# A change to a kernel

A Trainium2 kernel in raw Bass. Each change is traced through the code before it is run; then its result is given, and at the end why.

## The inputs

From the reference program:

~~~python
D_MODEL = 1024
BATCH = 1
SEQ = 256
DEPTH = 2
MEM_LEN = 256
N_EVEN = (DEPTH + 1) // 2
N_ODD = DEPTH // 2
MIX_WIDTH = D_MODEL
A_WIDTH = MIX_WIDTH // 2
A_CONV = 3
B_WIDTH = MIX_WIDTH - A_WIDTH
POOL_WINDOWS = (2, 4, 8, 16)
B_GROUP = B_WIDTH // len(POOL_WINDOWS)
IN_COLS = 3 * A_WIDTH + B_WIDTH
C_CONV = 31
XATTN_HEADS = 4
XATTN_HEAD_DIM = D_MODEL // XATTN_HEADS
D_FF = ((8 * D_MODEL // 3 + 255) // 256) * 256
N_EXPERTS = 8
TOP_K = 2
D_FF_EXPERT = 7 * D_MODEL // 2
EPS = 1e-6
DEPTH_2 = 1
CHUNK = 64
Q_BLOCK = 128
MEM_HEADS = 4
MEM_DIM = D_MODEL // MEM_HEADS
FOX_DIM = 64
FOX_W = D_MODEL // 4
FOX_HEADS = FOX_W // FOX_DIM
DIFF_QK_DIM = 32
DIFF_V_DIM = 2 * DIFF_QK_DIM
DIFF_W = D_MODEL // 4
DIFF_HEADS = DIFF_W // DIFF_V_DIM
HGRN_DIM = 128
HGRN_W = D_MODEL - FOX_W - DIFF_W
HGRN_HEADS = HGRN_W // HGRN_DIM
MIX_W = FOX_W + DIFF_W + HGRN_W
IN_SIZES = (FOX_W, FOX_W, FOX_W, FOX_HEADS, DIFF_W, DIFF_W, DIFF_W, HGRN_W, HGRN_W, HGRN_W, HGRN_W)
def setup_inputs(seed=0):
    out = dict(first_inputs(seed))
    for name, value in second_inputs(seed + 1).items():
        if name != "x":
            out[name + "_2"] = value
    return out
def setup_inputs(seed=0):
    import zlib
    import numpy as np
    out = dict(_drawn_inputs(seed))
    spreads = {}
    factors = {'xa_norm': 5.349,
     'lam_q2_2': 4.048,
     'lam_k2_2': 6.62,
     'diff_norm_g_2': 10.045,
     'hgrn_norm_g_2': 8.0,
     'fox_fb_2': 3.204,
     'lam_q1_2': 5.918,
     'lam_k1_2': 2.672}
    for name, (base, spread) in spreads.items():
        noise = np.random.default_rng([zlib.crc32(name.encode()), seed]).standard_normal(out[name].shape)
        drawn = base * np.exp(spread * noise) if base else spread * noise
        out[name] = jnp.asarray(drawn.astype(out[name].dtype))
    for name, factor in factors.items():
        out[name] = (out[name] * factor).astype(out[name].dtype)
    return out
~~~

## The kernel

This version passes the check below. Parts that the changes do not touch are left out, as marked.

~~~python
from contextlib import ExitStack
import numpy as np
import concourse.bass as bass
from concourse import mybir
F32 = mybir.dt.float32
F32R = mybir.dt.float32r
I32 = mybir.dt.int32
ALU = mybir.AluOpType
ACT = mybir.ActivationFunctionType
X = mybir.AxisListType.X
P = 128
T = 256
HALVES = T // P
D = 1024
# ... lines 15 to 67 left out
    return np.concatenate(parts, 1), resident
CONSTANTS, RESIDENT = constant_table()
VECTORS = [("ev_norm_mix", 8), ("ev_conv_a", 12), ("ev_pool_scale", 4), ("ev_norm_ffn", 8), ("od_norm_mix", 8),
           ("od_pw1_b", 16), ("od_dw_b", 8), ("od_ln_g", 8), ("od_ln_b", 8), ("od_norm_moe", 8),
           ("xa_norm", 16), ("xa_norm_mem", 16), ("od_dw_w", 248)]
VEC_AT = {}
for _name, _rows in VECTORS:
    VEC_AT[_name] = sum(r for _, r in VECTORS[:len(VEC_AT)])
VEC_TILES = -(-sum(r for _, r in VECTORS) // P)
VEC_ROWS = sum(r for _, r in VECTORS)
VEC_LOADS = sum((VEC_AT[n] + r - 1) // P - VEC_AT[n] // P + 1 for n, r in VECTORS)
UNITS = []
UNIT = {}
def _unit(name, weight, c0, n, columns, src, layer=0):
    UNIT[name] = len(UNITS)
    UNITS.append((weight, layer, c0, n, columns, src))
def _memory_units(tag, layer, wk, wv, v0):
    src = "memory" if tag == "B" else "x"
    for j in range(2):
        _unit(f"{tag}k{j}", wk, j * PANEL, PANEL, True, src, layer)
    for j in range(2):
        _unit(f"{tag}v{j}", wv, v0 + j * PANEL, PANEL, False, src, layer)
def _query_units(tag, layer, wq, wo):
    for j in range(2):
        _unit(f"{tag}q{j}", wq, j * PANEL, PANEL, True, "x", layer)
    for j in range(2):
        _unit(f"{tag}o{j}", wo, j * PANEL, PANEL, False, "attended", layer)
for _j, _n in enumerate(("h", "gb", "gc", "u")):
    _unit("in_" + _n, "ev_w_in", _j * PANEL, PANEL, True, "x")
_memory_units("A", 0, "xa_wkv", "xa_wkv", D)
for _j in range(2):
    _unit(f"mix{_j}", "ev_w_out", _j * PANEL, PANEL, False, "mixed")
_query_units("A", 0, "xa_wq", "xa_wo")
FFN_AT = len(UNITS)
for _j in range(2):
    _unit(f"gate{_j}", "od_pw1_w", D + _j * PANEL, PANEL, True, "x")
    _unit(f"value{_j}", "od_pw1_w", _j * PANEL, PANEL, True, "x")
_memory_units("B", 1, "xa_wkv", "xa_wkv", D)
for _j in range(2):
    _unit(f"pw2_{_j}", "od_pw2_w", _j * PANEL, PANEL, False, "conformed")
_query_units("B", 1, "xa_wq", "xa_wo")
MOE1_AT = len(UNITS)
_unit("fqk", "w_in_2", 0, 512, True, "x")
_unit("fv", "w_in_2", 512, 260, False, "x")
_unit("hf", "w_in_2", 2052, 512, False, "x")
_unit("dqk", "w_in_2", 772, 512, True, "x")
_unit("dv", "w_in_2", 1284, 256, False, "x")
_unit("hq", "w_in_2", 1540, 512, True, "x")
_unit("hi", "w_in_2", 2564, 512, False, "x")
_unit("hg", "w_in_2", 3076, 512, False, "x")
for _j in range(2):
    _unit(f"out{_j}", "w_out_2", _j * PANEL, PANEL, False, "mixers")
_memory_units("C", 0, "mem_wk_2", "mem_wv_2", 0)
_query_units("C", 0, "mem_wq_2", "mem_wo_2")
FFN_TURNS = D_FF // T
MOES = {
    1: dict(groups=8, members=1, chunks=7, slots=7, experts=8),
    2: dict(groups=4, members=4, chunks=1, slots=6, experts=16),
}
def stream(c):
    n = c["members"] * c["chunks"]
    order = [("gate", 0), ("up", 0)]
    for k in range(1, n):
        order += [("gate", k), ("up", k), ("down", k - 1)]
    order.append(("down", n - 1))
# ... lines 133 to 141 stand in the diff
ROWS_AT = 10
TOKEN = 4
FILLED = 5
UNFILLED = 1024.0
def ffn_half(kind, f):
    if kind == "gu":
        return 3 * f - 1 if f else 0
    return min(3 * f + 4, 3 * FFN_TURNS - 1)
def program(nc, ins, const_in, out):
    ctx = ExitStack()
    with ctx:
        def sb(name, shape, dt=F32):
            return ctx.enter_context(nc.sbuf_tensor(name, shape, dt))
        sems = {}
        def S(name):
            if name not in sems:
                sems[name] = ctx.enter_context(nc.semaphore(name))
            return sems[name]
        ring = sb("ring", [P, 7, HALF])
        w_high = sb("w_high", [P, SPLITS, HALF], F32R)
        w_low = sb("w_low", [P, SPLITS, HALF], F32R)
        parts = sb("parts", [P, 3 * KC * P], F32R)
        x_high, x_low = (parts[:, i * D:(i + 1) * D].rearrange("p (k t) -> p k t", t=P) for i in range(2))
        h_high, h_low = (parts[:, 2 * D + i * 512:2 * D + (i + 1) * 512].rearrange("p (k t) -> p k t", t=P) for i in range(2))
        const = sb("const", [P, RESIDENT])
        H = sb("H", [P, HALVES, D])
        XS = sb("XS", [P, HALVES, D])
        XT = ring[:, 6, :].rearrange("p (k t) -> p k t", t=T)
        XT_high = sb("XT_high", [P, KC, T], F32R)
        XT_low = parts[:, 0:KC * T].rearrange("p (k t) -> p k t", t=T)
        work = sb("work", [P, 12 * 1024])
        brow = sb("brow", [P, 2, D])
        cols = sb("cols", [P, VEC_TILES * P])
        small = sb("small", [P, 512])
        count = sb("count", [P, 2], I32)
        ps = ctx.enter_context(nc.psum_tensor("ps", [P, 8, 512], F32))
        def c_(name):
            a, n = CONST_COLS[name]
            if a >= RESIDENT:
                return ring[:, 6, a - RESIDENT:a - RESIDENT + n]
            return const[:, a:a + n]
        def w_(off, *shape):
            n = int(np.prod(shape))
            v = work[:, off:off + n]
            if len(shape) == 2:
                return v.rearrange("p (a b) -> p a b", b=shape[1])
            if len(shape) == 3:
                return v.rearrange("p (a b c) -> p a b c", b=shape[1], c=shape[2])
            return v
        small_top = [0]
        def sm(*shape):
            n = int(np.prod(shape))
            v = small[:, small_top[0]:small_top[0] + n]
            small_top[0] += n
            assert small_top[0] <= 512
            if len(shape) == 2:
                return v.rearrange("p (a b) -> p a b", b=shape[1])
            return v
        def vec(name, r=0):
            a = VEC_AT[name] + r
            return cols[:, a:a + 1]
        IDENT, ONES = c_("ident"), c_("ones")
        FQK, DQK, QH, KH = w_(0, 4, T), w_(1024, 4, T), w_(2048, 4, T), w_(3072, 4, T)
        KR, LF, HI, HG = w_(2048, 2, 512), w_(4096, 2, 512), w_(5120, 2, 512), w_(6144, 2, 512)
        FV, DV = w_(7168, 2, 256), w_(7680, 2, 256)
        MAPS = {n: (w_(at, 4, P), w_(at + 4 * P, 4, T)) for n, at in ((1, 8192), (2, 8192), (3, 9728))}
        MAPS_T = {n: (w_(at, 4, T), w_(at + 4 * T, 4, P)) for n, at in ((1, 9728), (2, 0))}
        ST, CR = w_(11264, 8, P), w_(8192, 4, P)
        PROB, PROBT, QT, KT, VM = w_(0, 2, 4, T), w_(2048, KC, T), w_(10240, KC, T), w_(6144, KC, T), w_(8192, HALVES, D)
        ssq, var, std, rstd, rstd16 = sm(2), sm(2), sm(2), sm(2), sm(2)
# ... lines 212 to 265 left out
        for u in range(len(UNITS) + 1):
# ... lines 267 to 298 left out
            first = T if u == 0 else 0
            panels.append(([((first, n - first), k_major(ins[weight], layer, c0 + first, n - first))],) + release)
# ... lines 301 to 356 left out
        def moe_sem(k, name):
            return S(f"moe{k}_{name}")
        @block.sync
        def _(sync):
# ... lines 361 to 371 left out
            def experts(k, source, panels_before):
# ... lines 373 to 375 left out
                sync.sem_inc(moe_sem(k, "split"), slots)
# ... lines 377 to 397 left out
            sync.dma_start(H[:, :, :], ins["x"][0].rearrange("(a p) d -> p a d", p=P)).then_inc(S("x_loaded"), 16)
# ... lines 399 to 421 left out
            for tc in range(2):
                sync.wait_ge(S("moe_done"), 2 + tc)
                sync.dma_start(out[0, tc * P:(tc + 1) * P, :], H[:, tc, :]).then_inc(S("x_loaded"), 16)
            sync.wait_ge(S("x_loaded"), 48)
        @block.gpsimd
        def _(pool):
# ... lines 428 to 439 left out
            def memory(turns, name):
                pool.wait_ge(S("turned"), 4 * turns)
                pool.dma_start(XS[:, :, :], ins[name][0].rearrange("(a p) d -> p a d", p=P)).then_inc(S("memory_loaded"), 16)
# ... lines 443 to 451 left out
            def expert_rows(k, source, ready, value, dst):
                if k == 2:
                    pool.wait_ge(S(ready), value)
                    pool.dma_start(row_store[k].rearrange("(a p) d -> p a d", p=P), source[:, :, :]).then_inc(S("rows_stored"), 16)
                    pool.wait_ge(S("xs_ready"), 7)
# ... lines 457 to 464 left out
                with pool.Fori(0, turns) as it:
                    pool.wait_ge(moe_sem(k, "outputs_by_act"), it + 1)
                    pool.sem_inc(S("rows_asked"), 1)
# ... lines 468 to 470 left out
                    pool.sem_inc(S("rows_asked"), 1)
# ... lines 472 to 474 left out
                pool.sem_inc(S("rows_asked"), 1)
# ... lines 476 to 493 left out
            fill_sums(1, H)
            row(0, ins["ln_in_g_2"].partition_broadcast(P))
            expert_rows(1, XS, "xs_ready", 4, H)
# ... lines 497 to 509 left out
            expert_rows(2, H, "h_ready", 6, XS)
        @block.tensor
        def _(pe):
            mm = nc.tensor.matmul
            seen = {"act": 0, "vector": 0}
            def project(name, first=False, halves=(0, 1), tcs=(0, 1)):
# ... lines 516 to 520 left out
                if u in split_at:
                    return project_parts(u, columns, n, pair, first, halves)
                wait_panel(pe, unit_panel[u])
                w = slot_kn(slot(unit_panel[u]))
                if columns:
                    for fb in range(n // P):
                        for kc in range(KC):
                            if first and fb == 0 and kc % 2 == 0:
# ... lines 529 to 539 left out
            def turn_half(half, src=H, shift=0):
# ... lines 541 to 554 left out
            def keep_busy(n, bank):
                for i in range(n):
                    nc.tensor.transpose(ps[:, bank, i % 4 * P:i % 4 * P + P], IDENT, IDENT)
# ... lines 558 to 588 left out
            def project_parts(u, columns, n, pair, first, halves):
                def columns_part(kc):
                    if first and kc % 2 == 0:
# ... lines 592 to 659 left out
            def memory_projections(tag, ready, value):
                turn(XS, ready, value, parts=(tag != "B"))
                if tag == "A":
                    evicted("in_gc")
                    keep_busy(20, 2 * (UNIT["Ak0"] % 2))
                for name in ("k0", "k1", "v0", "v1"):
                    project(tag + name, first=(name == "k0"), tcs=(0,) if tag + name == "Bv1" else (0, 1))
# ... lines 667 to 733 left out
            keep_busy(14, 1)
            turn(XS, "xs_ready", 1)
            keep_busy(24, 1)
            project("in_h", first=True)
# ... lines 738 to 744 left out
            memory_projections("A", "xs_ready", 2)
# ... lines 746 to 753 left out
            project("mix0", first=True)
# ... lines 755 to 794 left out
                wh, wl = ffn_parts("down", f)
                pe.wait_ge(S("ffn_hidden_split"), f + 1)
                for n in range(2):
                    for tc in range(2):
                        for fb in range(2):
                            if f == FFN_TURNS - 1 and (n, tc, fb) == (1, 1, 1):
                                pe.wait_ge(S("ffn_added"), 1)
                                turn_half(0)
                            t, o = slice(tc * P, (tc + 1) * P), fb * D + n * 512
                            last = product(ps[:, 4 + n * 2 + tc, :], (FH[:, fb, t], FL[:, fb, t]),
                                           (wh[:, o:o + 512], wl[:, o:o + 512]), start=(f == 0 and fb == 0),
                                           stop=(f == FFN_TURNS - 1 and fb == 1))
                    if f == FFN_TURNS - 1 and n == 0:
                        last.then_inc(S("sums_ready"), 1)
                last.then_inc(S("parts_read"), 1)
            hidden_ahead()
            turn_factor("ffn")
            for f in range(1, FFN_TURNS):
                hidden(f)
                down(f - 1)
            down(FFN_TURNS - 1)
            project_ahead("gate0", lambda: pe.wait_ge(S("ffn_added"), 2))
            turn_factor("gate")
            project("value0")
            project("gate1")
            project("value1")
            memory_projections("B", "xs_ready", 3)
            CO, SQ, HC = w_(2304, KC, T), w_(0, KC, T), w_(0, KC, T + CONV - 1)
            pe.wait_ge(S("glu"), 2)
            for b in range(TAPS_ON_PE):
                for k in range(CONV):
                    i = b * CONV + k
                    pe.wait_ge(S("diagonal_ready"), i + 1)
                    mm(ps[:, 4 + b, 0:T], w_(10240, DIAGONALS, P)[:, i % DIAGONALS, :], HC[:, KC - TAPS_ON_PE + b, k:k + T],
                       start=(k == 0), stop=(k == CONV - 1)).then_inc(S("diagonal_used"), 1)
            pe.wait_ge(S("features_by_vector"), 2)
            mm(ps[:, 6, 0:T], ONES, w_(4608, T), start=True, stop=False)
            pe.wait_ge(S("features_by_act"), 1)
            mm(ps[:, 6, 0:T], ONES, CO[:, 6, :], start=False, stop=False)
            mm(ps[:, 6, 0:T], ONES, CO[:, 7, :], start=False, stop=True).then_inc(S("sums_ready"), 1)
            keep_busy(16, 4)
            pe.wait_ge(S("features_by_act"), 2)
            for kc in range(KC):
                if kc == 4:
                    pe.wait_ge(S("features_by_vector"), 5)
                if kc == 6:
                    pe.wait_ge(S("features_by_act"), 3)
                last = mm(ps[:, 7, 0:T], ONES, SQ[:, kc, :], start=(kc == 0), stop=(kc == KC - 1))
            last.then_inc(S("sums_ready"), 1)
            seen["act"] += 4
            seen["vector"] += 4
            project("Bv1", tcs=(1,))
            project("pw2_0", first=True)
            project("pw2_1", halves=(0,))
            evicted("pw2_0")
            turn_half(0)
            project("pw2_1", halves=(1,))
            attention("B", 1, None, None, None)
            def route(k, ready, value, src):
                if k == 2:
                    turn_by_tokens(src, ready, value)
                pe.wait_ge(S("router_split"), 1)
                E, G = MOES[k]["experts"], MOES[k]["groups"]
                for kc in range(KC):
                    if k == 1:
# ... lines 860 to 865 stand in the diff
                                  start=(kc == 0 and part is XT_high), stop=(kc == KC - 1 and part is XT_low))
                last.then_inc(S("logits_ready"), 1)
                pe.wait_ge(S("logit_rows"), k)
                for tc in range(2):
                    last = mm(ps[:, 5, 32 + tc * 16:32 + tc * 16 + E], LOGIT_ROWS[0:2 * E, tc * P:(tc + 1) * P], PARTS_SUM[k][0:2 * E, :],
                              start=True, stop=True)
                last.then_inc(S("logits_ready"), 1)
                keep_busy(FILL_CHOICE[k], 6)
                pe.wait_ge(S("chosen"), k)
                before = c_("before")
                mm(ps[:, 5, 0:G], before, SEL[:, 0, 0:G], start=True, stop=True)
                mm(ps[:, 5, 8:8 + G], ONES, SEL[:, 0, 0:G], start=True, stop=False)
                mm(ps[:, 5, 8:8 + G], before, SEL[:, 1, 0:G], start=False, stop=True)
                mm(ps[:, 5, 16:16 + G], ONES, SEL[:, 0, 0:G], start=True, stop=False)
                mm(ps[:, 5, 16:16 + G], ONES, SEL[:, 1, 0:G], start=False, stop=True).then_inc(S("ranks_ready"), 1)
            def experts(k, x):
                c = MOES[k]
                M, NS, C, halves = c["members"], c["slots"], c["members"] * c["chunks"], stream(c)
                N = len(halves)
                PR, PR_SCALED, HID = w_(0, 2, P), w_(256, 2, P), w_(1536, 4, P)
                def gather():
                    keep_busy(FILL_RANKS, 6)
                    pe.wait_ge(moe_sem(k, "picked"), 1)
                    for kc in range(KC):
                        for tc in range(2):
                            last = mm(ps[:, kc // 2, kc % 2 * P:kc % 2 * P + P], H[:, tc, kc * P:(kc + 1) * P],
                                      (PR_SCALED if k == 1 else PR)[:, tc, :], start=(tc == 0), stop=(tc == 1))
                        if kc % 2:
                            last.then_inc(S("first_gathered"), 1)
                def find_rows(turn):
                    pe.wait_ge(moe_sem(k, "picked"), turn + 2)
                    for tc in range(2):
                        last = mm(ps[:, 7, 0:FILLED + 1], PR[:, tc, :], CBS[:, tc, :], start=(tc == 0), stop=(tc == 1))
                    last.then_inc(moe_sem(k, "rows_found"), 1)
                def turn_rows(turn):
                    pe.wait_ge(moe_sem(k, "rows_loaded"), turn * 16)
                    for kc in range(KC):
                        last = nc.tensor.transpose(ps[:, 5 + kc // 4, kc % 4 * P:kc % 4 * P + P], expert_in[:, kc * P:(kc + 1) * P], IDENT)
                    last.then_inc(moe_sem(k, "gathered"), 1)
                def turn_picks():
                    pe.wait_ge(S("last_picked"), k)
                    for tc in range(2):
                        last = nc.tensor.transpose(ps[:, 7, T + tc * P:T + (tc + 1) * P], PR[:, tc, :], IDENT)
                    last.then_inc(S("small_turned"), 1)
                def scatter(i):
                    if i == 0:
                        pe.wait_ge(S("picks_ready"), k)
                    if i < 2:
                        pe.wait_ge(S("outputs_by_vector"), 2 * (k - 1) + i + 1)
                    if i >= 2:
                        pe.wait_ge(S("added"), 4 * (k - 1) + (i - 1))
                    columns = slice(i % 2 * 512, i % 2 * 512 + 512)
                    mm(ps[:, 5 + i % 2, :], picksT[:, i // 2, :], y_high[:, columns], start=True, stop=False)
                    mm(ps[:, 5 + i % 2, :], picksT[:, i // 2, :], y_low[:, columns], start=False, stop=True)\
                        .then_inc(S("scattered"), 1)
                pe.sem_inc(moe_sem(k, "read"), SPLITS)
                gather()
                def a_turn(it):
                    first = isinstance(it, int)
                    if not first:
                        pe.wait_ge(moe_sem(k, "gathered_split"), it + 2)
                    def turn_hidden(ch):
                        pe.wait_ge(moe_sem(k, "gated"), it * C + (ch + 2))
                        for fb in range(4):
                            last = nc.tensor.transpose(ps[:, 4, fb * P:(fb + 1) * P], HID[:, fb, :], IDENT)
                        last.then_inc(moe_sem(k, "hidden_turned"), 1)
                    for j, (kind, ch, half) in enumerate(halves):
                        if first and j < 2:
# ... lines 934 to 952 left out
                        else:
                            bank = 0 if kind == "gate" else 1
                            if half == 0:
                                pe.wait_ge(moe_sem(k, "silu" if kind == "gate" else "gated"), it * C + (ch + 1))
# ... lines 957 to 965 left out
                        if first and j == 1:
# ... lines 967 to 977 left out
                if k == 1:
                    keep_busy(80, 0)
                pe.wait_ge(S("added"), 4 * k)
            route(1, None, None, None)
            experts(1, XS)
            turn_by_tokens(H, "h_ready", 2)
# ... lines 984 to 989 left out
            def fox_scores():
                evicted("fqk")
                for tc in range(2):
# ... lines 993 to 998 left out
                    for place, h in enumerate(HEAD_ORDER):
                        o = places[place]
                        first, second = (minus_logf[:, i, h:h + 1].broadcast_to([P, P]) for i in range(2))
                        last = mm(o[:, 0:P], first, upto, start=False, stop=(tc == 0), skip_group_check=True)
                        if tc == 1:
                            mm(o[:, P:T], first, ones, start=False, stop=False, skip_group_check=True)
# ... lines 1005 to 1015 left out
            def turn_map(n):
                first, second = MAPS[n]
                pe.wait_ge(S("probs_ready"), 2 * n)
                for place in range(4):
                    o = ps[:, 4 + place // 2, place % 2 * T:place % 2 * T + T]
                    nc.tensor.transpose(o[:, 0:P], first[:, place, :], IDENT)
# ... lines 1022 to 1024 left out
            def attend_map(n, v):
                first, second = MAPS_T[n]
                pe.wait_ge(S("probsT_by_act"), n)
                pe.wait_ge(S("probsT_by_vector"), n)
                for place, h in enumerate(HEAD_ORDER):
                    d = slice(h * 64, (h + 1) * 64)
                    mm(ps[:, 7, d], first[:, place, 0:P], v[:, 0, d], start=True, stop=True)
                    o = ps[:, 7, T + h * 64:T + (h + 1) * 64]
                    mm(o, first[:, place, P:T], v[:, 0, d], start=True, stop=False)
# ... lines 1034 to 1072 left out
            project("fqk", first=True)
# ... lines 1074 to 1116 left out
            keep_busy(16, 6)
# ... lines 1118 to 1139 left out
            pe.wait_ge(S("xs_ready"), 5)
            turn_half(0, XS, 2)
            out_half(0, 0)
            out_half(1, 0, (0,))
            pe.wait_ge(S("xs_ready"), 6)
            turn_half(1, XS, 2)
# ... lines 1146 to 1148 left out
            turn_ahead(XS, "memory_loaded", 48)
# ... lines 1150 to 1155 left out
            turn_ahead(H, "h_ready", 4)
# ... lines 1157 to 1159 left out
            keep_busy(50, 6)
            route(2, "h_ready", 6, H)
            experts(2, H)
        @block.scalar
        def _(act):
# ... lines 1165 to 1179 left out
            def layer_norm(src=H):
# ... lines 1181 to 1188 left out
            def rms(src, ready, n, junk=XS, shared=True):
# ... lines 1190 to 1247 left out
            def memory_norm(tag):
                rms(XS, "memory_loaded", 16 * ("ABC".index(tag) + 1), junk=w_(10240, HALVES, D), shared=False)
# ... lines 1250 to 1288 left out
            def attention(tag, a, gain, ready):
# ... lines 1290 to 1305 left out
                if ready:
# ... lines 1307 to 1310 left out
                    rms(H, *ready)
# ... lines 1312 to 1327 left out
            rms(H, "x_loaded", 16)
# ... lines 1329 to 1354 left out
            rms(H, "h_updated", 2)
# ... lines 1356 to 1375 left out
            rms(H, "ffn_added", 2, junk=w_(6144, HALVES, D))
# ... lines 1377 to 1421 left out
            def experts(k):
# ... lines 1423 to 1451 left out
                def a_turn(it):
                    def silu(ch):
                        act.wait_ge(moe_sem(k, "read"), it * N + (chunk_at(ch) + 2 + SPLITS))
                        A(SG, ps[:, 0, :], ACT.Silu).then_inc(moe_sem(k, "silu"), 1)
# ... lines 1456 to 1459 left out
                    for j in range(N):
# ... lines 1461 to 1464 left out
                        for ch in range(C):
                            if j == chunk_at(ch) + 4:
                                silu(ch)
# ... lines 1468 to 1496 left out
            squares(H, "h_updated", 4, XS, True)
# ... lines 1498 to 1504 left out
            squares(H, "moe_done", 1, XS, False)
# ... lines 1506 to 1580 left out
            layer_norm(XS)
        @block.vector
        def _(dve):
# ... lines 1584 to 1587 left out
            def rsqrt(dst=None, src=None):
                n_["rt"] += 1
                dve.wait_ge(S("deviation_ready"), n_["rt"])
                step(V.reciprocal(dst if dst is not None else rstd, src if src is not None else std))
            def factor(junk=XS):
                n_["sq"] += 1
                step(V.tensor_tensor_reduce(out=junk[:, 1, :], in0=H[:, 1, :], in1=H[:, 1, :], scale=1.0, scalar=0.0,
# ... lines 1595 to 1597 left out
            def factor_rows(name):
                row, rows = FACTOR[name]
                for tc in range(2):
                    last = V.tensor_scalar(rows[:, tc, :], ONES, rstd[:, tc:tc + 1], None, MUL)
# ... lines 1602 to 1605 left out
            def rms(src, dst, eps, gain=None):
                n_["sq"] += 1
                if src is H:
# ... lines 1609 to 1614 left out
                for tc in range(2):
                    if gain is None:
                        last = V.tensor_scalar(dst[:, tc, :], src[:, tc, :], rstd[:, tc:tc + 1], None, MUL)
                    else:
                        last = V.scalar_tensor_tensor(dst[:, tc, :], src[:, tc, :], rstd[:, tc:tc + 1], g, MUL, MUL)
                if gain is not None:
                    use_row(gain, last)
                    dve.sem_inc(S("xs_ready"), 1)
                else:
                    last.then_inc(S("xs_ready"), 1)
# ... lines 1625 to 1665 left out
            def add_unit(name, j, scale=None, signal=None):
                u = UNIT[name]
                unit_ready(dve, u)
                h = H[:, :, j * 512:(j + 1) * 512]
# ... lines 1670 to 1683 left out
            def use_row(b, last):
                last.then_inc(S(f"brow{b}_used"), 1)
                dve.wait_ge(S(f"brow{b}_used"), n_[f"b{b}"])
# ... lines 1687 to 1690 left out
            def layer_norm(signal, src=H, beside=None, summed=False):
# ... lines 1692 to 1701 left out
                use_row(gain_row[0], last)
# ... lines 1703 to 1708 left out
                for tc in range(2):
                    last = V.scalar_tensor_tensor(H[:, tc, :], centred[:, tc, :], rstd[:, tc:tc + 1], b, MUL, ADD)
                    if tc == 0:
                        last.then_inc(S(signal), 1)
                use_row(1 - gain_row[0], last)
                dve.sem_inc(S(signal), 1)
# ... lines 1715 to 1748 left out
            def attention(tag, a, gain):
# ... lines 1750 to 1774 left out
                if gain:
# ... lines 1776 to 1778 left out
                    step(V.tensor_scalar(rstd16, rstd, 1.0 / 16, None, MUL))
# ... lines 1780 to 1816 left out
            rms(H, XS, EPS)
# ... lines 1818 to 1830 left out
            rms(XS, XS, EPS)
# ... lines 1832 to 1863 left out
            dve.sem_inc(S("pooled"), 1)
# ... lines 1865 to 1885 left out
            dve.sem_inc(S("h_updated"), 1)
            attention("A", 0, ("xa_norm", 0))
            dve.sem_inc(S("h_updated"), 1)
# ... lines 1889 to 1927 left out
            def ffn_add(n):
                for tc in range(2):
                    h = H[:, tc, n * 512:(n + 1) * 512]
                    last = V.scalar_tensor_tensor(h, ps[:, 4 + 2 * n + tc, :], rstd[:, tc:tc + 1], h, MUL, ADD)
# ... lines 1932 to 1951 left out
            for j in range(2):
# ... lines 1953 to 1960 left out
                dve.sem_inc(S("gate_scaled"), 1)
# ... lines 1962 to 1970 left out
                V.tensor_tensor(inner, PAIRS[u % 2].rearrange("p a (b t) -> p (a b) t", t=T), by_token, MUL)\
                    .then_inc(S(f"unit_read{u % 2}"), 1)
                dve.wait_ge(S(f"unit_read{u % 2}"), u // 2 + 1)
                dve.wait_ge(S("gate_curved"), FFN_TURNS + j + 1)
                for b in range(4):
                    last = V.scalar_tensor_tensor(inner[:, b, :], inner[:, b, :], vec("od_pw1_b", 4 * j + b),
                                                  w_(6144, 4, T)[:, b, :], ADD, MUL)
                last.then_inc(S("glu"), 1)
                dve.wait_ge(S("glu"), j + 1)
                if j == 0:
                    rms(XS, XS, EPS)
                    lows(halves_to("value1"))
            columns(XT, ("xa_norm_mem", 8))
            for k in range(CONV):
                for kc in range(KC - TAPS_ON_PE):
                    if kc >= 4:
                        last = tap(kc, k)
                    elif k + EARLY_TAPS < CONV:
                        last = tap(kc, k + EARLY_TAPS)
                step(last)
            V.tensor_reduce(VAR, CO[:, 0:6, :].rearrange("p k t -> p t k"), X, ADD).then_inc(S("features_by_vector"), 1)
            lows(halves_to("pw2_0", -1))
            dve.wait_ge(S("sums_ready"), 2)
            rep = lambda a, n: a.rearrange("p (a t) -> p a t", a=1).broadcast_to([P, n, T])
            for i in range(2):
                part = CO[:, 4 * i:4 * i + 4, :]
                V.scalar_tensor_tensor(part, rep(ps[:, 6, 0:T], 4), -1.0 / D, part, MUL, ADD).then_inc(S("features_by_vector"), 1)
            dve.wait_ge(S("features_by_vector"), 4)
            V.tensor_tensor(SQ[:, 4:6, :], CO[:, 4:6, :], CO[:, 4:6, :], MUL).then_inc(S("features_by_vector"), 1)
            lows(halves_to("pw2_0"))
            dve.wait_ge(S("sums_ready"), 3)
            V.tensor_scalar(VAR, ps[:, 7, 0:T], 1.0 / D, EPS, MUL, ADD).then_inc(S("variance_ready"), 1)
            rsqrt(RST, STD)
            for i in range(4):
                part = CO[:, 2 * i:2 * i + 2, :]
                V.tensor_tensor(part, part, rep(RST, 2), MUL).then_inc(S("standard"), 1)
            for kc in range(KC):
                if kc % 2 == 0:
                    n_["act"] += 1
                    dve.wait_ge(S("columns_by_act"), n_["act"])
                last = V.tensor_tensor(XT_low[:, kc, :], SQ[:, kc, :], XT_high[:, kc, :].bitcast(F32), SUB)
                if kc % 2:
                    last.then_inc(S("columns_by_vector"), 1)
            lows(halves_to("pw2_1"))
            b = row(0)
            use_row(0, V.tensor_tensor(H[:, :, :], H[:, :, :], b.rearrange("p (a n) -> p a n", a=1).broadcast_to([P, 2, D]), ADD))
            add_unit("pw2_0", 0)
            lows(halves_to("Bq0", -1))
            columns_low(("xa_norm", 8), 0)
            lows(halves_to("Bq0"))
            add_unit("pw2_1", 1)
            update_done("pw2_1")
            dve.sem_inc(S("h_updated"), 1)
            attention("B", 1, ("xa_norm", 8))
            dve.sem_inc(S("h_updated"), 1)
            def first_best(values, a, n, best, pick, tmp):
                v3 = lambda t: t.rearrange("p (a n) -> p a n", n=1).broadcast_to([P, a, n])
                iom = IOM[:, 0:n].rearrange("p (a n) -> p a n", a=1).broadcast_to([P, a, n])
                step(V.tensor_reduce(best, values, X, ALU.max))
                step(V.tensor_tensor(tmp, values, v3(best), ALU.is_equal))
                step(V.tensor_tensor(tmp, tmp, iom, MUL))
                step(V.tensor_reduce(VI[:, 0:a], tmp, X, ALU.min))
                step(V.tensor_tensor(pick, iom, v3(VI[:, 0:a]), ALU.is_equal))
            def remove(values, pick):
# ... lines 2035 to 2040 stand in the diff
                step(V.tensor_scalar(RK[:, :, 0:G], RK[:, :, 0:G], -1.0, None, ADD))
                for tc in range(2):
                    if k == 1:
                        last = V.tensor_scalar(w_(256, 2, P)[:, tc, :], c_("iota"), RK[:, tc, 0:1], rstd[:, tc:tc + 1], ALU.is_equal, MUL)
                    else:
                        last = V.tensor_scalar(w_(0, 2, P)[:, tc, :], c_("iota"), RK[:, tc, 0:1], None, ALU.is_equal)
                last.then_inc(moe_sem(k, "picked"), 1)
            def first_gathered_low(k):
                for p in range(4):
                    dve.wait_ge(S("first_gathered_high"), 4 * (k - 1) + p + 1)
                    src = ps[:, p, 0:2 * P].rearrange("p (k t) -> p k t", t=P)
                    for i in range(2):
                        kc = 2 * p + i
                        if k == 1:
                            last = V.scalar_tensor_tensor(x_low[:, kc, :], src[:, i, :], vec("od_norm_moe", kc), x_high[:, kc, :].bitcast(F32), MUL, SUB)
                        else:
                            last = V.tensor_tensor(x_low[:, kc, :], src[:, i, :], x_high[:, kc, :].bitcast(F32), SUB)
                    if p % 2:
                        last.then_inc(moe_sem(k, "gathered_split"), 1)
            def ranks(k):
                c = MOES[k]
                G, M = c["groups"], c["members"]
                V.tensor_scalar(RK[:, :, G:2 * G], RK[:, :, 0:G], -float(P), None, ADD)
                V.memset(RK[:, :, 2 * G:2 * G + 1], -1.0)
                V.memset(CB[:, :, 2 * G * M:(2 * G + 1) * M], 0.0)
                V.tensor_copy(CB[:, :, G * M:2 * G * M], CB[:, :, 0:G * M])
                step(V.tensor_reduce(CMAX, ps[:, 5, 16:16 + G], X, ALU.max))
                step(V.tensor_scalar(CMAX, CMAX, float(P), float(G), ALU.is_gt, MUL))
                V.tensor_scalar(count[:, k - 1:k], CMAX, float(G), None, ADD).then_inc(S("turns_ready"), 1)
            def experts(k, dst):
                c = MOES[k]
                M, C, halves = c["members"], c["members"] * c["chunks"], stream(c)
                N, NS = len(halves), c["slots"]
                PR, HID, SG = w_(0, 2, P), w_(1536, PANEL), w_(2048, PANEL)
                iota = c_("iota")
                def pick(turn):
                    for tc in range(2):
                        last = V.tensor_copy(CBS[:, tc, 0:M], CB[:, tc, bass.ds(turn * M, M)])
                        if k == 2 and isinstance(turn, int) and turn == 0:
                            continue
                        last = V.tensor_scalar(PR[:, tc, :], iota, RK[:, tc, bass.ds(turn, 1)], None, ALU.is_equal)
                    last.then_inc(moe_sem(k, "picked"), 1)
                def pick_last(turn):
                    for tc in range(2):
                        last = V.tensor_scalar(PR[:, tc, :], iota, RK[:, tc, bass.ds(turn, 1)], None, ALU.is_equal)
                    last.then_inc(S("last_picked"), 1)
                def gathered_low(turn):
                    dve.wait_ge(moe_sem(k, "gathered_high"), turn)
                    V.tensor_tensor(x_low[:, :, :], ps[:, 5:7, :].rearrange("p b (k t) -> p (b k) t", t=P),
                                    x_high[:, :, :].bitcast(F32), SUB)
                    V.tensor_copy(GS[:, 0:M], ps[:, 7, 0:M]).then_inc(moe_sem(k, "gathered_split"), 1)
                def places():
                    V.tensor_scalar(next_at[:, :], ps[:, 7, FILLED:FILLED + 1], UNFILLED, SPARE, ADD, ALU.min)
                def move_places(turn):
                    dve.wait_ge(moe_sem(k, "rows_added"), turn * 16 + 32)
                    V.tensor_copy(add_at[:, :], next_at[:, :]).then_inc(moe_sem(k, "places_moved"), 1)
                def rows_wanted(turn):
                    dve.wait_ge(moe_sem(k, "rows_found"), turn + 1)
                    dve.wait_ge(moe_sem(k, "places_moved"), turn)
                    places()
                    V.tensor_copy(rows_at[:, :], ps[:, 7, TOKEN:TOKEN + 1]).then_inc(moe_sem(k, "rows_wanted"), 1)
                def picks_ready():
                    dve.wait_ge(S("small_turned"), 2 + k)
                    V.tensor_copy(picksT[:, :, :], ps[:, 7, T:2 * T].rearrange("p (a t) -> p a t", t=P))\
                        .then_inc(S("picks_ready"), 1)
                def outputs_low():
                    for n in range(2):
                        dve.wait_ge(S("last_outputs"), 2 * (k - 1) + n + 1)
                        V.tensor_tensor(y_low[:, n * 512:(n + 1) * 512], ps[:, 2 + n, :], y_high[:, n * 512:(n + 1) * 512].bitcast(F32), SUB)\
                            .then_inc(S("outputs_by_vector"), 1)
                def add(i):
                    dve.wait_ge(S("scattered"), 4 * (k - 1) + (i + 1))
                    d = dst[:, i // 2, i % 2 * 512:(i % 2 + 1) * 512]
                    if k == 1:
                        last = V.tensor_tensor(d, d, ps[:, 5 + i % 2, :], ADD)
# ... lines 2116 to 2132 stand in the diff
                        dve.wait_ge(moe_sem(k, "read"), it * N + (chunk_at(ch) + 4 + SPLITS))
                        dve.wait_ge(moe_sem(k, "silu"), it * C + (ch + 2))
                        m = ch // c["chunks"]
                        V.scalar_tensor_tensor(HID, ps[:, 1, :], GS[:, m:m + 1], SG, MUL, MUL).then_inc(moe_sem(k, "gated"), 1)
                    def hidden_low(ch):
                        dve.wait_ge(moe_sem(k, "hidden_high"), it * C + (ch + 1))
                        V.tensor_tensor(h_parts[ch % 2][1], ps[:, 4, :].rearrange("p (k t) -> p k t", t=P),
                                        h_parts[ch % 2][0].bitcast(F32), SUB).then_inc(moe_sem(k, "hidden_split"), 1)
# ... lines 2141 to 2151 stand in the diff
                            move_places(it)
                        if j == ROWS_AT + 3:
                            rows_wanted(it + 1)
                        for ch in range(C):
                            if j == chunk_at(ch) + 6:
                                hidden_rows(ch)
                            if j == chunk_at(ch) + 8:
                                hidden_low(ch)
                        if j == N - 1:
                            hidden_low(C - 1)
                            gathered_low(it + 1)
                        if isinstance(it, int) and j < SPLITS:
                            continue
                        dve.wait_ge(moe_sem(k, "high"), it * N + (j + 1))
                        V.tensor_tensor(w_low[:, j % SPLITS, :], ring[:, j % NS, :], w_high[:, j % SPLITS, :].bitcast(F32), SUB)\
                            .then_inc(moe_sem(k, "split"), 1)
                a_turn(0)
                dve.wait_ge(S("turns_ready"), k)
                turns = dve.value_load(count[0:1, k - 1:k], min_val=c["groups"], max_val=2 * c["groups"])
                with dve.Fori(1, turns) as it:
                    a_turn(it)
                pick_last(turns - 1)
                if k == 1:
                    lows(halves_to("fqk", -1))
                picks_ready()
                outputs_low()
                dve.wait_ge(S("rows_back"), 16 * k)
                for i in range(4):
                    add(i)
                dve.wait_ge(S("added"), 4 * k)
            columns_low(("od_norm_moe", 0), 1)
            factor()
            dve.wait_ge(S("const_loaded"), 16)
            dve.wait_ge(S("logits_ready"), 2)
            e8 = lambda t: t[:, :, 0:8]
            step(V.tensor_copy(e8(LG), ps[:, 5, 32:64].rearrange("p (a e) -> p a e", e=16)[:, :, 0:8]))
            first_best(e8(LG), 2, 8, V0[:, 0:2], e8(O0), e8(TA))
            remove(e8(LG), e8(O0))
            first_best(e8(LG), 2, 8, V1[:, 0:2], e8(O1), e8(TA))
            step(V.tensor_tensor(SEL, e8(O0), e8(O1), ADD))
            dve.sem_inc(S("chosen"), 1)
            step(V.tensor_tensor(PAIRW[:, 0, :], V1[:, 0:2], V0[:, 0:2], SUB))
            rsqrt()
            V.tensor_tensor(PAIRW[:, 0, :], PAIRW[:, 0, :], rstd, MUL).then_inc(S("exp_wanted"), 1)
            first_picks(1)
            first_low(1, 2)
            first_gathered_low(1)
            dve.wait_ge(S("exp_ready"), 1)
            step(V.tensor_scalar(PAIRW[:, 2, :], PAIRW[:, 1, :], 1.0, None, ADD))
            step(V.reciprocal(PAIRW[:, 2, :], PAIRW[:, 2, :]))
            r3 = lambda t, n: t.rearrange("p (a n) -> p a n", n=1).broadcast_to([P, 2, n])
            step(V.scalar_tensor_tensor(e8(CB), e8(O1), 1.0, r3(PAIRW[:, 1, :], 8), MUL, MUL))
            step(V.tensor_tensor(e8(CB), e8(CB), e8(O0), ADD))
            step(V.tensor_tensor(e8(CB), e8(CB), r3(PAIRW[:, 2, :], 8), MUL))
            ranks(1)
            experts(1, H)
            dve.sem_inc(S("moe_done"), 1)
            scaled, centred = w_(6144, HALVES, D), w_(0, HALVES, D)
            g = row(1)
            for tc in range(2):
                last = V.tensor_tensor_reduce(out=scaled[:, tc, :], in0=H[:, tc, :], in1=g, scale=1.0, scalar=0.0, op0=MUL, op1=ADD,
                                              accum_out=mean[:, tc:tc + 1])
            use_row(1, last)
            n_["sq"] += 1
# ... lines 2216 to 2223 left out
            use_row(0, last)
# ... lines 2225 to 2228 left out
            for tc in range(2):
                last = V.scalar_tensor_tensor(H[:, tc, :], centred[:, tc, :], rstd[:, tc:tc + 1], w_(11264, D), MUL, ADD)
                if tc == 0:
                    last.then_inc(S("h_ready"), 1)
            use_row(1, last)
            gain_row[0] = 1
            dve.sem_inc(S("h_ready"), 1)
# ... lines 2236 to 2279 left out
            V.tensor_copy(XS[:, :, 0:256], ps[:, 7, :].rearrange("p (a n) -> p a n", a=2)).then_inc(S("small_read"), 1)
# ... lines 2281 to 2295 left out
            dve.sem_inc(S("diff_map"), 1)
# ... lines 2297 to 2299 left out
            use_row(0, masked_map(1))
            dve.sem_inc(S("diff_map"), 1)
# ... lines 2302 to 2304 left out
            first, second = w_(8192, 12 * P), w_(9728, 12 * P)
            V.scalar_tensor_tensor(first, second, nlam[:, 0:1], first, MUL, ADD).then_inc(S("probs_ready"), 2)
# ... lines 2307 to 2336 left out
            OD, OH = XS[:, :, 256:512], XS[:, :, 512:1024]
# ... lines 2338 to 2354 left out
            for lv in range(8):
# ... lines 2356 to 2358 left out
                if lv == 3:
                    head_variance(h4(OD), h4(XS[:, :, 512:768]), 64)
# ... lines 2361 to 2363 left out
            dve.sem_inc(S("xs_ready"), 1)
# ... lines 2365 to 2371 left out
            V.tensor_tensor(OH, OH, HG, MUL).then_inc(S("xs_ready"), 1)
            dve.wait_ge(S("xs_ready"), 6)
# ... lines 2374 to 2387 left out
            V.tensor_scalar(XS[:, :, :], H[:, :, :], ALPHA, None, MUL).then_inc(S("xs_ready"), 1)
# ... lines 2389 to 2399 left out
            dve.sem_inc(S("chosen"), 1)
# ... lines 2401 to 2416 left out
            experts(2, XS)
# ... lines 2418 to 2422 left out
            for tc in range(2):
                last = V.scalar_tensor_tensor(centred[:, tc, :], XS[:, tc, :], mean[:, tc:tc + 1], g, ADD, MUL)
            use_row(gain_row[0], last)
# ... lines 2426 to 2429 left out
            for tc in range(2):
                V.scalar_tensor_tensor(H[:, tc, :], centred[:, tc, :], rstd[:, tc:tc + 1], b, MUL, ADD).then_inc(S("moe_done"), 1)
# ... lines 2432 to 2451 left out
~~~

## The check

Each version is built for the chip and then run in the instruction-level simulator with its race detector on. The run must end, and the outputs must be finite and agree with the reference within bounds. A version can fail by a data race, a semaphore race, a deadlock, NaN or inf, wrong values, a read of memory that it has not written, or a refusal by the build. The simulator fills memory that was never written with NaN and refuses most reads of bytes that still belong to an earlier tile.

## Change 1, to the kernel above

~~~diff
--- before.py
+++ after.py
@@ -133,9 +133,8 @@
     return [(kind, k, half) for kind, k in order for half in range(2)]
 def chunk_at(k):
     return 0 if k == 0 else 4 + 6 * (k - 1)
-FILL_CHOICE = {1: 18, 2: 22}
+FILL_CHOICE = {1: 24, 2: 26}
 FILL_RANKS = 8
-ROWS_SCALED_AT = 9
 PICK_AT = 8
 MOVE_AT = 12
 EMPTY_AT = 3
@@ -860,6 +859,7 @@
                         if kc == 4:
                             evicted("Bo1")
                             turn_half(1)
+                            keep_busy(10, 0)
                     column_pair(kc)
                     for part in (XT_high, XT_low):
                         last = mm(ps[0:2 * E, 4, 0:T], router_parts[k][:, kc, :], part[:, kc, :],
@@ -2035,6 +2035,8 @@
                 step(V.scalar_tensor_tensor(values, pick, -REMOVED, values, MUL, ADD))
             def first_picks(k):
                 G = MOES[k]["groups"]
+                dve.sem_inc(moe_sem(k, "silu"), 1)
+                dve.sem_inc(moe_sem(k, "gated"), 1)
                 dve.wait_ge(S("ranks_ready"), k)
                 r = ps[:, 5, 0:16].rearrange("p (a e) -> p a e", e=8)[:, :, 0:G]
                 step(V.scalar_tensor_tensor(RK[:, :, 0:G], r, 1.0, SEL[:, :, 0:G], ADD, MUL))
@@ -2116,17 +2118,17 @@
                     else:
                         last = V.scalar_tensor_tensor(d, d, 1.0, ps[:, 5 + i % 2, :], MUL, ADD, accum_out=halves_sum[:, i:i + 1])
                     last.then_inc(S("added"), 1)
-                dve.sem_inc(moe_sem(k, "silu"), 1)
-                dve.sem_inc(moe_sem(k, "gated"), 1)
                 pick(0)
                 def first_places():
                     dve.wait_ge(moe_sem(k, "rows_found"), 1)
                     step(V.tensor_copy(GS[:, 0:M], ps[:, 7, 0:M]))
                     places()
-                def rows_scaled(tc):
-                    return V.scalar_tensor_tensor(XS[:, tc, :], H[:, tc, :], rstd[:, tc:tc + 1], g, MUL, MUL)
                 if k == 1:
                     g = row(0)
+                    for tc in range(2):
+                        last = V.scalar_tensor_tensor(XS[:, tc, :], H[:, tc, :], rstd[:, tc:tc + 1], g, MUL, MUL)
+                    use_row(0, last)
+                    dve.sem_inc(S("xs_ready"), 1)
                 def a_turn(it):
                     first = isinstance(it, int)
                     def hidden_rows(ch):
@@ -2141,11 +2143,6 @@
                     for j in range(N):
                         if first and j == 4:
                             first_places()
-                        if first and k == 1 and j == ROWS_SCALED_AT:
-                            rows_scaled(0)
-                        if first and k == 1 and j == ROWS_SCALED_AT + 2:
-                            use_row(0, rows_scaled(1))
-                            dve.sem_inc(S("xs_ready"), 1)
                         if j == PICK_AT:
                             pick(it + 1)
                         if j == MOVE_AT:
~~~

### Trace

1. The diff, hunk by hunk.
 - `FILL_CHOICE` goes from 18/22 to 24/26: more filler transposes into PSUM bank 6 in `route`. `ROWS_SCALED_AT` is deleted.
 - `keep_busy(10, 0)` is added in `route(1)` at `kc == 4`: TensorE writes to bank 0.
 - `dve.sem_inc` of `moe{k}_silu` and `moe{k}_gated` enters `first_picks(k)`.
 - The same two increments leave `experts(k)`. The scaled write of `XS` from `H`, `rstd` and `g` is now inline before `a_turn`, with `use_row(0, last)` and the `xs_ready` increment. The helper `rows_scaled` is deleted.
 - The two conditions that used `ROWS_SCALED_AT` leave `a_turn`.

2. Names. The printed uses of `ROWS_SCALED_AT` and `rows_scaled` are all removed. `first` is still set in `a_turn` and used at `j == 4`. `g`, `tc` and `last` in the new block are locals of `experts`, and `pick` has its own `last`. Nothing printed is left undefined.

3. `FILL_CHOICE`. `keep_busy(n, bank)` writes `ps[:, bank, i % 4 * P:...]`, so 24 or 26 transposes revisit the same four 128-column blocks, i from 0 to 23 or 25. Could someone still read bank 6? For k=1 the call stands after every `column_pair(kc)` and after the wait on `logit_rows`, and the 18 earlier transposes covered all four blocks already. The next users, `ranks` in bank 5 and `FILL_RANKS` in bank 6, follow on TensorE, whose PSUM writes land in issue order according to the Trainium skill's PSUM page. Only the duration changes.

4. `keep_busy(10, 0)`: does bank 0 still hold unread data? Unit numbers: the four `in_` units are 0–3, the A memory 4–7, mix 8–9, A query/out 10–13, gate/value 14–17, B memory 18–21, pw2 22–23, Bq 24–25, Bo0 26, Bo1 27. `keep_busy(20, 2 * (UNIT["Ak0"] % 2))` shows that unit u owns the bank pair from `2 * (u % 2)`. So Bo0 lies in banks 0–1 and Bo1 in 2–3.

5. The new call follows `evicted("Bo1")`, which names the other pair. What orders it after the reads of Bo0? `add_unit` is a VectorE addition and is called j=0 before j=1 in the printed pw2 case. The body of `evicted` and the B attention are left out. VectorE's queue is strict FIFO by the PSUM page, so a completion for Bo1's addition follows that for Bo0's if the same order holds. `turn_half(0)` must also have run earlier for `column_pair(0)`, and it needs the final left half of `H`, which needs Bo0 added. Bank 0 is free by that data dependence.

6. Could the filler overwrite what `turn_half(1)` just produced? In the last `down`, `turn_half(0)` runs after `ffn_added >= 1`, which frees sum banks 4 and 5. One half is four chunks of 256 columns, which is two banks. The router logits go to `ps[0:2 * E, 4, 0:T]` after `column_pair(0)`, in agreement with kc 0–1 in bank 4. So half 1 uses banks 6–7, and bank 0 is apart from them.

7. Accumulation state: the logit group open at kc=4 lies in bank 4. A transpose into bank 0 can clear only bank 0's written bits, since the zero region is one bank. The next bank 0 user is `gather`, with `start=(tc == 0)`, on the same engine. The operands of the filler are `IDENT`, already used so. This closes.

8. The moved increments: what did they guard? The waits are `pe.wait_ge(..."silu" if kind == "gate" else "gated"), it * C + (ch + 1))` at half 0. In turn 0 the halves j=0,1 (gate, chunk 0) take the `first and j < 2` branch. At j=2 (up, chunk 0) TensorE needs `gated >= 1` and then writes bank 1. That credit is now given before `first_gathered_low(k)` has read bank 1, where gathered kc 2–3 lie. Can TensorE overwrite bank 1 too early?

9. TensorE reaches j=2 only after j=0 and j=1, which contract all eight kc against `x_high` and `x_low`. `first_gathered_low` increments `gathered_split` after p=1 (banks 0–1 read, kc 0–3 ready) and after p=3 (kc 4–7). The steady wait `gathered_split >= it + 2`, 3 at it=1, agrees with two first increments. ScalarE's reads for `first_gathered_high` come before, because VectorE waits on them. The waits of the first branch are among lines left out, but those matmuls cannot read a correct `x_low` without them. So bank 1's readers have finished before j=2. Bank 0 has the same shield at j=0.

10. Counts with C=7 in k=1: initial 1 on each semaphore. Gate chunk 1 needs `silu >= 2`, the credit plus ScalarE's first. `turn_hidden(0)` needs `gated >= 2`. Middle, chunk 3: gate needs 4, the credit plus three. Last, chunk 6: gate needs 7, and `gated >= 8` for its transpose. At it=1, chunk 0 needs 8, which is 1+7. The totals are unchanged provided `first_picks` runs once per k.

11. Does it for k=2? The call lies in lines left out. `pick(0)` skips writing `PR` when `k == 2` at turn 0, and TensorE's gather waits on `picked >= 1`, whose increment is printed only in `first_picks` and `pick`. The unscaled `w_(0, 2, P)` branch in `first_picks` exists for that call. One call per k follows.

12. Can different increments now satisfy one wait? `silu` comes from VectorE once and then ScalarE. ScalarE's first needs `read` from TensorE's gate chunk 0, which needs `gathered_split` from VectorE, issued after the credit in the new place. In the old place the credit came later than `gathered_split`. `gated` is from VectorE alone. Both are sequencer increments that do not by themselves vouch for earlier datapath work, and step 9 does not ask that of them.

13. The early scaling: is `XS` free? ScalarE's `squares(H, "h_updated", 4, XS, True)` and VectorE's `factor()` use `XS` as junk. `rsqrt()` waits for `deviation_ready` and precedes `first_picks(1)`, so both are over, and `rstd` is complete through `step`. TensorE's gather reads `H`, not `XS`. The next junk use, `squares(H, "moe_done", 1, ...)`, comes after the experts.

14. Is `H` stable, and is `g` present? VectorE writes `H` only in `add(i)`, later. `g = row(0)` stood at this very place before, so no new wait on the row load appears ahead of `a_turn`; `use_row` waits only on this block's own last instruction.

15. `xs_ready` reaches 4 after that wait, with both token halves written, and `pool` waits on exactly `"xs_ready", 4` before `expert_rows(1, XS, ...)`. Delay cycle? `pick(0)` and its `picked` increment precede the scaling; `first_places` still follows at j=4. VectorE waits on nothing that needs those later steps. Pool is released sooner, before turn 1 needs stored rows.

16. Weighing: the riskiest change is the early `gated` credit over bank 1. It closes on `last.then_inc(moe_sem(k, "gathered_split"), 1)`, which gates the two matmul halves ahead of the up projection. The bank 0 filler closes on Bo0's addition preceding the second half's turn, with some helper lines unseen. No fault was found, so a pass is the forecast.

Verdict before the run: it passes the check (chance of passing: 88 in 100).

### Result

The version passed the check. It also gave the right result on a Trainium2 chip.

## Why change 1 passed

A near version failed with a data race:

~~~text
PsumBankConflict: PSUM bank conflict (core 0): Activation READ(ps) and the earlier PE WRITE(ps) both use PSUM bank 6, partitions 0-31, and nothing orders them: the earlier instruction is PE instruction #3641 and engine Activation is only synchronized with PE instructions through #3627.
Prior Instruction I-5528 :  PE Matmult out=[dt.float32@ps_set+3200:[[4096, 128], [1, 128]]] in=[dt.float32@const_set:[[640, 128], [1, 128]], dt.float32@const_set:[[640, 128], [1, 128]]] start_tensor_calc=True stop_tensor_calc=True is_transpose=True tile_size=(128, 128) tile_position=(0, 0) 
[cut]
~~~

From that version to this one:

~~~diff
--- before.py
+++ after.py
@@ -860,5 +860,5 @@
                             evicted("Bo1")
                             turn_half(1)
-                            keep_busy(10, 6)
+                            keep_busy(10, 0)
                     column_pair(kc)
                     for part in (XT_high, XT_low):
~~~

The filler's bank is the easiest place to break. `turn_half(1)` has just put the second half's transposes where ScalarE will read them, and the next TensorE instructions are ten transposes with no wait before them. `keep_busy(10, 0)` sends them to bank 0. Bo0 owned that bank, and by then its sums must be in `H`, since the half turned earlier depends on them; the bodies that order this are left out.

The near version differs only in `keep_busy(10, 6)`. Its message names an ScalarE read of `ps` in bank 6 and an earlier TensorE transpose whose input and identity are the same `const` block, as in `keep_busy`. ScalarE is synchronized with TensorE only through #3627, while the transpose is #3641. That fits a wait met by the half's transposes, which the filler then follows; likely the reader is the split of the turned columns, since the message does not print it.

The deciding rule is in the message and on the skill's PSUM page: two engines on one bank and quadrant need an order between them, even at different addresses. On a chip such a pair raises `PSUM_COLLISION` if the accesses overlap; no chip run of the near version is shown. The chosen version gave the right result on a chip.

The trace in hindsight. The forecast was right. Steps 5 to 7 decide it: step 6 put half 1 in "banks 6–7", and the near version's bank 6 conflict agrees. Step 5 rested on the left-out bodies of `evicted` and the B attention; step 6 inferred the banks because `turn_half` is not printed; steps 9 and 11 rested on the left-out first-turn branch and the k=2 call of `first_picks`. The pass settles, for the simulator, the doubts over bank 0, the early `gated` credit and the single k=2 credit; the chip run shows a right result there too.

To carry over. When filler transposes are added right after a group whose PSUM output another engine still has to read, check that their bank is neither one of that group's banks nor one with an unfinished reader: the reader's wait covers only the earlier group.
